# A change to a kernel

A Trainium2 kernel in Tile. Each change is traced through the code before it is run; then its result is given, and at the end why.

## The inputs

From the reference program:

~~~python
D_MODEL = 1024
BATCH = 1
SEQ = 256
DEPTH = 1
N_MIXERS = 3
CONF_CONV_WIDTH = 31
POOL_WINDOWS = (2, 4, 8, 16)
POOL_GROUPS = len(POOL_WINDOWS)
POOL_GROUP_DIM = D_MODEL // POOL_GROUPS
SHORT_CONV_WIDTH = 3
FFN_CONV_WIDTH = 3
D_FF = 2816
RMS_EPS = 1e-6
LN_EPS = 1e-5
N_A = (DEPTH + N_MIXERS - 1) // N_MIXERS
N_B = (DEPTH + N_MIXERS - 2) // N_MIXERS
N_C = (DEPTH + N_MIXERS - 3) // N_MIXERS
DEPTH_2 = 2
CHUNK = 64
N_MEM = 256
HEAD_DIM = 64
MIX_WIDTH = (D_MODEL * 3) // 4
N_MIX_HEADS = MIX_WIDTH // HEAD_DIM
MEM_WIDTH = D_MODEL - MIX_WIDTH
N_MEM_HEADS = MEM_WIDTH // HEAD_DIM
DECAY_LORA = 64
AAA_LORA = 64
GATE_LORA = 128
Q_BLOCK = 128
N_MIXERS_2 = 2
N_RWKV = (DEPTH_2 + 1) // 2
N_SB = DEPTH_2 // 2
ALPHA = (2 * DEPTH_2) ** 0.25
BETA = (8 * DEPTH_2) ** -0.25
LNX_EPS = 64e-5
RWKV_SHIFT = 3 * MIX_WIDTH + DECAY_LORA + AAA_LORA + GATE_LORA
RWKV_IN = RWKV_SHIFT + MEM_WIDTH
SB_IN = 3 * MIX_WIDTH + MEM_WIDTH
_drawn_inputs = setup_inputs
def setup_inputs(seed=0):
    out = dict(first_inputs(seed))
    for name, value in second_inputs(seed + 1).items():
        if name != "x":
            out[name + "_2"] = value
    return out
def setup_inputs(seed=0):
    import zlib
    import numpy as np
    out = dict(_drawn_inputs(seed))
    spreads = {}
    factors = {'norm_pre_mix': 3.3,
     'norm_post_mix': 3.123,
     'norm_post_ffn': 3.879,
     'a_pw1_b': 7.69,
     'a_dw_b': 4.049,
     'a_ln_g': 2.985,
     'a_ln_b': 8.0,
     'a_pw2_b': 5.195,
     'f_dw_b': 6.976,
     'rwkv_w_up_2': 8.0,
     'rwkv_k_k_2': 4.919,
     'rwkv_k_a_2': 2.982,
     'rwkv_lnx_g_2': 8.0,
     'rwkv_lnx_b_2': 8.0}
    for name, (base, spread) in spreads.items():
        noise = np.random.default_rng([zlib.crc32(name.encode()), seed]).standard_normal(out[name].shape)
        drawn = base * np.exp(spread * noise) if base else spread * noise
        out[name] = __import__('jax').numpy.asarray(drawn.astype(out[name].dtype))
    for name, factor in factors.items():
        out[name] = (out[name] * factor).astype(out[name].dtype)
    return out
~~~

## The kernel

This version passes the check below. Parts that the changes do not touch are left out, as marked.

~~~python
from contextlib import ExitStack
import numpy as np
import concourse.bass as bass
import concourse.tile as tile
from concourse import mybir
F32 = mybir.dt.float32
F32R = mybir.dt.float32r
AF = mybir.ActivationFunctionType
ALU = mybir.AluOpType
AX = mybir.AxisListType
PSUM = bass.MemoryType.PSUM
P = 128
T = 256
KD = 8
NF = 22
HD = 64
NP = 6
CW = 31
UNIT = 1024
# ... lines 20 to 27 left out
CONV_ORDER = [4, 5, 0, 1, 2, 3, 6, 7]
# ... lines 29 to 33 left out
ALPHA = 4.0 ** 0.25
RMS_EPS = 1e-6
LN_EPS = 1e-5
# ... lines 37 to 89 left out
def lay_out(inp, parts=ALL):
# ... lines 91 to 102 left out
    def square(w, first=0):
# ... lines 104 to 139 left out
    for i in range(2):
        for n in (1, 2):
# ... lines 142 to 146 left out
            if n == 1 and i == 1 and "sb" in parts:
                sb = inp["sb_w_in_2"][0]
# ... lines 149 to 160 left out
class Stream:
# ... lines 162 to 168 left out
        self.raw, self.parts = {}, {}
# ... lines 170 to 172 left out
            t = b.wraw.tile([P, 2 * UNIT], F32, name="wraw", tag="wraw")
# ... lines 174 to 177 left out
        for _ in range(self.n_split, upto):
# ... lines 179 to 184 left out
    def split_hi(self):
        b = self.b
        i, h = divmod(self.n_split + len(self.half), 2)
        if i >= len(self.chunks):
            return
        self.load(i + 1)
        raw = self.raw[i][:, h * UNIT:(h + 1) * UNIT]
        hi = b.whi.tile([P, UNIT], F32R, name="whi", tag="whi")
        b.nc.scalar.copy(out=hi, in_=raw)
        self.half.append((raw, hi))
    def split_lo(self):
        if not self.half:
            return
        b = self.b
        raw, hi = self.half.pop(0)
        lo = b.wlo.tile([P, UNIT], F32R, name="wlo", tag="wlo")
        b.nc.vector.tensor_tensor(out=lo, in0=raw, in1=hi.bitcast(F32), op=ALU.subtract)
        self.parts[self.n_split] = (hi, lo)
        self.n_split += 1
        if self.n_split % 2 == 0:
            i = self.n_split // 2 - 1
            self.raw.pop(i)
            self.load(i + 1 + b.RAW)
    def take(self, ahead=True):
        u = self.n_use
        self.split(u + 1 + (self.b.LEAD if ahead else 0))
        self.n_use += 1
        return self.parts.pop(u)
class Builder:
    RAW = 3
# ... lines 215 to 221 stand in the diff
        self.npool = 0
        e = ctx.enter_context
        self.const = e(tc.tile_pool(name="const", bufs=1))
        self.wraw = e(tc.tile_pool(name="wraw", bufs=self.RAW))
        self.whi = e(tc.tile_pool(name="whi", bufs=self.LEAD + 3))
        self.wlo = e(tc.tile_pool(name="wlo", bufs=self.LEAD + 2))
        self.act = e(tc.tile_pool(name="act", bufs=1))
        self.ps_gu = e(tc.tile_pool(name="ps_gu", bufs=2, space=PSUM))
        self.xr = self.act.tile([P, KD, T], F32, name="xr")
        self.open_x()
        self.ys = self.act.tile([P, KD, 2, T], F32, name="ys")
        self.fillers = None
        self.bg = []
        self.pre = None
    def mark(self, name):
        pass
    def open_x(self):
# ... lines 239 to 246 stand in the diff
    def k(self, name):
        if name == "ident":
            return self.head[:, HEAD:]
        o, n = COFF[name]
        return self.cst[:, o:o + n]
    def pool(self, name, space=None, bufs=1, **kw):
        if space is not None:
            kw["space"] = space
        self.npool += 1
        return self.tc.tile_pool(name=f"{name}{self.npool}", bufs=bufs, reuse_waits="tile", **kw)
    def enter_dense(self, tmp=True):
        self.dense = ExitStack()
        self.ps_st = self.dense.enter_context(self.pool("ps_st", PSUM))
        self.ps_acc = self.dense.enter_context(self.pool("ps_acc", PSUM))
        if tmp:
            self.open_tmp()
    def open_tmp(self):
        self.tmp = self.dense.enter_context(self.pool("tmp", None, 2, side="right"))
    def leave_dense(self):
        self.dense.close()
    def gu_tile(self):
        return self.ps_gu.tile([P, 2, T], F32, name="gu", tag="gu")
    def acc_tile(self, i):
        return self.ps_acc.tile([P, 2, T], F32, name=f"acc{i}", tag=f"acc{i}")
# ... lines 271 to 277 left out
        for _ in range(n):
# ... lines 279 to 286 left out
        for _ in range(n):
# ... lines 288 to 294 left out
    def mm_lo(self, out, wl, x, start):
        self.nc.tensor.matmul(out, lhsT=wl, rhs=x[:, 0, :], start=start, stop=False,
                              skip_group_check=True)
    def mm3(self, out, wh, wl, x, start, stop):
        mm = self.nc.tensor.matmul
        mm(out, lhsT=wh, rhs=x[:, 0, :], start=start, stop=False, skip_group_check=True)
        mm(out, lhsT=wh, rhs=x[:, 1, :], start=False, stop=False, skip_group_check=True)
        self.mm_lo(out, wl, x, False)
    def mm_wide(self, bank, wh, wl, x, start, stop):
        self.mm_lo(bank[:, 0, :], wl, x, start)
        self.nc.tensor.matmul(bank, lhsT=wh, rhs=x, start=False, stop=stop, skip_group_check=True)
    def gemm_out(self, ps, x):
        for _ in self.gemm_out_parts(ps, x):
            pass
    def gemm_out_parts(self, ps, x):
        wh, wl = self.stream.take()
        for k in range(KD):
            c = slice(k * P, k * P + P)
            self.mm3(ps, wh[:, c], wl[:, c], x[:, k], k == 0, k == KD - 1)
            if k % 2 and k < KD - 1:
                yield 0.66, 1.1 if k == 1 else 0.0, 0.0
    def gemm_wide(self, bank, x):
        wh, wl = self.stream.take()
        for k in range(KD):
# ... lines 319 to 324 stand in the diff
            c = slice(k * P, k * P + P)
            for q in range(3):
                for i, (wh, wl) in enumerate(ws):
# ... lines 328 to 333 stand in the diff
            c = slice(k * P, k * P + P)
            for bank, (_, wl) in zip(banks, ws):
                self.mm_lo(bank[:, 0, :], wl[:, c], x[:, k], k == 0)
            for bank, (wh, _) in zip(banks, ws):
                self.nc.tensor.matmul(bank, lhsT=wh[:, c], rhs=x[:, k], start=False, stop=k == KD - 1,
                                      skip_group_check=True)
    def gemm_tok(self, ps, x, u):
        mm = self.nc.tensor.matmul
        wh, wl = self.stream.take()
        for m in range(4):
            k = 4 * u + m
            c = slice(m * T, m * T + T)
            for i in range(2):
                t = slice(i * P, i * P + P)
                mm(ps[:, i, :], lhsT=x[:, k, 0, t], rhs=wh[:, c], start=k == 0 and i == 0, stop=False,
                   skip_group_check=True)
                mm(ps[:, i, :], lhsT=x[:, k, 0, t], rhs=wl[:, c], start=False, stop=False,
                   skip_group_check=True)
                mm(ps[:, i, :], lhsT=x[:, k, 1, t], rhs=wh[:, c], start=False, stop=k == KD - 1,
                   skip_group_check=True)
            yield
    def gemm_acc(self, acc, x, first):
        for _ in self.gemm_acc_parts(acc, x, first):
            pass
    def gemm_acc_parts(self, acc, x, first):
        wh, wl = self.stream.take()
        for o in range(KD):
            c = slice(o * P, o * P + P)
# ... lines 362 to 368 stand in the diff
                     i == self.NT - 1)
        ws = [self.stream.take(False) for _ in range(2)]
        n = self.NT - 1
        for i0, i1 in ((0, n), (n, n + 1)):
            for b in range(2):
                for i in range(i0, i1):
                    for o in range(2):
                        tile(ws[b], b, o, i)
                if b == 0:
                    self.stream.split_hi()
        self.stream.split_hi()
        self.stream.split_lo()
# ... lines 381 to 387 stand in the diff
        ws = [self.stream.take(False) for _ in range(2)]
        self.stream.split_hi()
        for k in (4, 6, 5, 7):
            b, o = divmod(k, 2)
            for i in range(self.NT):
# ... lines 393 to 399 stand in the diff
                st.sum(4, 5, "dve")
                st.sum(6, 7, "dve")
                st.sum(5, 6, None)
# ... lines 403 to 409 stand in the diff
            for i in range(KD - self.NT):
# ... lines 411 to 466 stand in the diff
            self.stream.split_lo()
        unit(0, 0, 6)
        parts = st.finish_parts(eps, func)
        next(parts)
        unit(0, 6, 8)
# ... lines 472 to 497 stand in the diff
        self.nc.scalar.copy(out=hi, in_=src)
        self.nc.vector.tensor_tensor(out=lo, in0=src, in1=hi.bitcast(F32), op=ALU.subtract)
    def setup(self):
        nc = self.nc
        c = self.const
        first = "first" in self.parts
        x = self.xr.rearrange("p k t -> p (k t)")
        if first:
# ... lines 506 to 514 left out
        if first:
# ... lines 516 to 523 left out
        self.preload(AF.Silu if first else AF.Sqrt)
        self.epst = {}
        for e in (RMS_EPS, LN_EPS, 4 * LN_EPS):
# ... lines 527 to 537 left out
    def ln_out(self, bc, g, b):
# ... lines 539 to 547 left out
        for i, (k0, k1) in enumerate(groups):
            norm(i, 1)
            for k in range(k0, k1):
                nc.scalar.activation(out=(self.xr if self.last else self.xh)[:, k, :],
                                     in_=self.ys[:, k, 0, :], func=AF.Identity,
                                     scale=g[:, k:k + 1], bias=b[:, k:k + 1])
# ... lines 554 to 564 left out
    def rms_scale(self, bc, src, pairs=None):
        nc = self.nc
        for k0, k1 in pairs or self.apply_tiles():
# ... lines 568 to 583 left out
    def mod_load(self, n):
        for i in range(self.n_mod, min(self.n_mod + n, 48)):
            raw = self.modp.tile([P, UNIT], F32, name="mraw", tag="mraw")
# ... lines 587 to 598 left out
    def open_memory(self):
# ... lines 600 to 602 left out
        mp = self.memp.enter_context(self.pool("memp"))
# ... lines 604 to 614 left out
        self.nc.scalar.copy(out=self.memk, in_=self.mem_ps[0])
        self.nc.scalar.copy(out=self.memv, in_=self.mem_ps[1])
# ... lines 617 to 624 left out
    def ffn(self, conv, st, on_tile, li=None):
        self.mark("ffn")
        with self.pool("ffn") as self.fp:
# ... lines 628 to 637 left out
            def banks(j):
# ... lines 639 to 649 left out
            first = [banks(n), banks(n + 1)]
            (self.gemm_outs if conv else self.gemm_wides)(first[0] + first[1], self.xx)
            for j, bk in enumerate(first):
# ... lines 653 to 655 left out
            for j in range(n + 2, NF):
                bk = banks(j)
                for o in range(2):
                    if conv:
                        self.gemm_out(bk[0][:, o, :], self.xx)
                    else:
                        self.gemm_wide(bk[o], self.xx)
                    advance()
                gate(j, bk)
            self.mark("down")
            self.preload(AF.Sqrt)
            if li is not None:
                self.raw_gains(li)
            i = 0
            for o in range(KD):
                acc = self.acc_tile(o % 4)
                for j in range(NF):
                    if i % 8 == 0:
                        wh, wl = self.stream.take()
                    c = slice(i % 8 * P, i % 8 * P + P)
                    self.mm_wide(acc, wh[:, c], wl[:, c], hs[j], j == 0, j == NF - 1)
                    i += 1
                    if o == 0 and j in (4, 8):
                        advance()
# ... lines 680 to 686 stand in the diff
    def wide_gate(self, banks, j, hh, hl):
        nc = self.nc
        lows = self.fp.tile([P, 2, T], F32, name="lows", tag="lows", bufs=2)
        gs = self.fp.tile([P, 2, T], F32, name="gs", tag="gs", bufs=2)
        g, u = gs[:, 0, :], gs[:, 1, :]
        nc.scalar.copy(out=lows[:, 0, :], in_=banks[0][:, 1, :])
        nc.vector.tensor_tensor(out=g, in0=banks[0][:, 0, :], in1=lows[:, 0, :], op=ALU.add)
        nc.scalar.copy(out=lows[:, 1, :], in_=banks[1][:, 1, :])
        nc.scalar.activation(out=g, in_=g, func=AF.Silu)
        yield
        nc.vector.tensor_tensor(out=u, in0=banks[1][:, 0, :], in1=lows[:, 1, :], op=ALU.add)
        nc.vector.tensor_tensor(out=u, in0=u, in1=g, op=ALU.mult)
        nc.scalar.copy(out=hh, in_=u)
        yield
        nc.vector.tensor_tensor(out=hl, in0=u, in1=hh.bitcast(F32), op=ALU.subtract)
    def pre_gate(self, pre, hh, hl):
        nc = self.nc
        g, u = pre
        nc.scalar.activation(out=g, in_=g, func=AF.Silu)
        yield
        nc.vector.tensor_tensor(out=u, in0=u, in1=g, op=ALU.mult)
        nc.scalar.copy(out=hh, in_=u)
        yield
        nc.vector.tensor_tensor(out=hl, in0=u, in1=hh.bitcast(F32), op=ALU.subtract)
    def conv_gate(self, banks, j, hh, hl):
        nc = self.nc
        gu, = banks
        sg, h = u = [self.fp.tile([P, T], F32, name=f"u{i}", tag=f"u{i}", bufs=2) for i in range(2)]
        for i in range(2):
            f = j + i * NF
            nc.scalar.activation(out=u[i], in_=gu[:, i, :], func=AF.Identity,
                                 scale=self.vec("f_dw_w", 2 * 2 * NF + f), bias=self.vec("f_dw_b", f))
# ... lines 719 to 727 left out
        nc.scalar.copy(out=hh, in_=h)
# ... lines 729 to 740 left out
    def pointwise_conv(self, cp):
# ... lines 742 to 763 left out
        def add(i, j, n):
            nc.vector.tensor_tensor(out=sq[:, i:i + n, :], in0=sq[:, i:i + n, :], in1=sq[:, j:j + n, :],
                                    op=ALU.add)
# ... lines 767 to 771 left out
        st, bc = (self.ps_st.tile([P, 2, T], F32, name=nm, tag=nm) for nm in ("st", "bc"))
# ... lines 773 to 799 left out
        nc.scalar.copy(out=rms, in_=bc[:, 0, :])
# ... lines 801 to 808 left out
        bias = self.const.tile([P, 2, KD], F32, name="sbias")
# ... lines 810 to 813 left out
        order = CONV_ORDER
        npe, ndv = N_PE_CONV, KD - N_PE_CONV
        first = [j for j in order if j >= ndv]
        banks = [self.acc_tile(i) for i in range(4)] + [self.gu_tile(), self.gu_tile()] + [
            self.ps_st.tile([P, 2, T], F32, name=nm, tag=nm) for nm in ("st", "bc")]
# ... lines 819 to 871 left out
        st = Norm(self, True)
# ... lines 873 to 891 left out
            def first():
                nc.vector.tensor_scalar(out=y, in0=ups[j][:, 0:T], scalar1=self.vec("a_dw_w", j),
                                        scalar2=self.vec("a_dw_b", j), op0=ALU.mult, op1=ALU.add)
# ... lines 895 to 924 left out
        slot = sum(c for c, _ in self.bg) / (4 * npe)
        sh[first[0]] = shifts(first[0])
        done = []
        for n, j in enumerate(first):
# ... lines 929 to 944 left out
            nc.scalar.activation(out=self.ys[:, j, 0, :], in_=cv, func=AF.Identity,
                                 bias=self.vec("a_dw_b", j))
# ... lines 947 to 952 left out
    def pointwise_out(self, st, later):
# ... lines 954 to 956 left out
        for _ in range(CV[1]):
            self.stream.split_lo()
        bc = st.finish(LN_EPS, AF.Silu, False)
# ... lines 960 to 967 left out
        for i, (k0, k1) in enumerate(groups):
            norm(i, 1)
            for k in range(k0, k1):
                nc.scalar.activation(out=self.ys[:, k, 0, :], in_=self.ys[:, k, 0, :], func=AF.Silu,
                                     scale=self.vec("a_ln_g", k), bias=self.vec("a_ln_b", k))
# ... lines 973 to 978 left out
        st = Norm(self, False)
        def on_tiles(k0, k1, ps):
# ... lines 981 to 996 left out
        bc = st.finish(RMS_EPS, None, fill=fill[:2])
        st = Norm(self, False)
        for k0, k1 in self.rms_scale(bc, self.ys[:, :, 0, :]):
# ... lines 1000 to 1002 left out
        bc = st.finish(RMS_EPS, AF.Silu, fill=fill[2:])
        for k0, k1 in self.rms_scale(bc, self.xr):
# ... lines 1005 to 1011 left out
    def conv_ffn(self):
        nc = self.nc
        self.mod_later(20, 24)
        st = Norm(self, False, 1)
# ... lines 1016 to 1019 left out
        self.ffn(True, st, on_tile)
# ... lines 1021 to 1025 left out
        self.mark("ffn norm")
        bc = st.finish(RMS_EPS, AF.Silu)
        for k0, k1 in self.rms_scale(bc, self.ys[:, :, 0, :]):
            self.rms_add(k0, k1, gg)
            self.split_act(self.xh[:, k0:k1, :], self.xl[:, k0:k1, :], self.xr[:, k0:k1, :])
    def residual(self, scale):
        def on_tiles(k0, k1, ps):
            self.nc.vector.scalar_tensor_tensor(out=self.ys[:, k0:k1, 0, :], in0=self.xr[:, k0:k1, :],
                                                scalar=scale, in1=ps, op0=ALU.mult, op1=ALU.add)
        return on_tiles
    def ln_end(self, st, eps, li, func):
        bc = st.finish(eps, func)
        self.ln_out(bc, self.vec("ln_g_2", li * 8, 8), self.vec("ln_b_2", li * 8, 8))
    def swiglu_ln(self, li, func):
        st = Norm(self, True, 1)
        def on_tile(k, ps):
            y = self.ys[:, k, 0, :]
            self.nc.vector.scalar_tensor_tensor(out=y, in0=self.xr[:, k, :], scalar=2 * ALPHA,
                                                in1=ps[:, 1, :], op0=ALU.mult, op1=ALU.add)
            self.nc.vector.tensor_tensor(out=y, in0=ps[:, 0, :], in1=y, op=ALU.add)
        self.last = li == 5
        self.ffn(False, st, on_tile, None if self.last else li)
        self.mark("ffn norm")
# ... lines 1049 to 1066 stand in the diff
    def build(self):
        nc = self.nc
        self.need_mem = "rwkv" in self.parts or "sb" in self.parts
        self.last = False
        self.stream = Stream(self, self.chunks())
        with self.tc.manual_schedule():
            self.mark("setup")
            if "first" in self.parts:
                with self.pool("modp", None, 5) as self.modp:
# ... lines 1076 to 1083 left out
                    self.enter_dense()
                    self.conformer()
                    self.conv_ffn()
            else:
                self.setup()
                self.stream.load(self.RAW)
                self.enter_dense()
                self.open_memory()
                self.pump(1000)
                self.close_memory()
# ... lines 1094 to 1109 stand in the diff
            self.xpool.close()
class Norm:
    def __init__(self, b, mean, late=2):
        self.b, self.mean, self.late, self.n = b, mean, late, 0
        self.q = 0 if mean else 1
        self.sums = {}
        self.rest = []
    def square(self, k0, k1, src=None):
        b = self.b
        y = b.ys[:, k0:k1, 0, :] if src is None else src
        b.nc.scalar.activation(out=b.ys[:, k0:k1, 1, :], in_=y, func=AF.Square)
    def sum(self, k0, k1, eng):
        b, q = self.b, self.q
        for k in range(k0, k1):
            t = b.ys[:, k]
            self.n += 1
            if eng is None or self.n > KD - self.late:
# ... lines 1127 to 1129 left out
            else:
                prev, out = self.sums[eng]
                if out is None:
                    out = b.tmp.tile([P, 2, T], F32, name="nsum", tag=f"nsum{len(self.sums)}", bufs=1)
# ... lines 1134 to 1136 left out
    def add(self, k0, k1, src=None, eng="pool"):
        self.square(k0, k1, src)
        self.sum(k0, k1, eng)
# ... lines 1140 to 1143 left out
    def finish(self, eps, func, ahead=True, fill=(0, 0)):
        b = self.b
        parts = self.finish_parts(eps, func)
# ... lines 1147 to 1150 left out
        bc = next(parts)
        b.fill(fill[1], b.WARM)
        return bc
    def finish_parts(self, eps, func):
        b, nc = self.b, self.b.nc
        assert self.n == KD
        st = b.ps_st.tile([P, 2, 2], F32, name="st", tag="st")
# ... lines 1158 to 1182 left out
        bc = b.ps_st.tile([P, 2, T], F32, name="bc", tag="bc")
# ... lines 1184 to 1191 left out
class Mixer:
# ... lines 1193 to 1199 left out
    def ps(self):
        return self.pr.tile([P, 512], F32, name="r", tag="r")
    def acquire(self, *names):
        while not all(self.free[n] for n in names):
# ... lines 1204 to 1209 left out
    def add(self, gen, prio=1):
        self.tasks.append([prio, self.now, gen])
        self.tasks.sort(key=lambda t: t[0])
# ... lines 1213 to 1222 left out
    def weave(self, main):
# ... lines 1224 to 1226 left out
        while self.tasks:
            order = list(self.tasks)
# ... lines 1229 to 1256 left out
    def mem_attention(self, tl, spot):
        nc, b, mp = self.nc, self.b, self.mp
# ... lines 1259 to 1261 left out
        for h in range(2):
# ... lines 1263 to 1273 left out
            for a in range(2):
                nc.scalar.activation(out=ex[a], in_=sc[:, a, :], func=AF.Exp, scale=0.125,
                                     bias=nmx[:, a:a + 1], accum_out=sm[:, a:a + 1])
# ... lines 1277 to 1288 left out
            for m in range(2):
                nc.scalar.copy(out=pt[m], in_=tp[:, m, :])
# ... lines 1291 to 1296 left out
            nc.scalar.copy(out=spot[r, :], in_=out[r, :])
# ... lines 1298 to 1300 left out
    def mem_tile(self, name):
        return self.mp.tile([P, T], F32, name=name)
    def mem_done(self, tl, spot):
        pass
    def mem_split(self):
        b = self.b
        for tl in range(2):
            b.split_act(b.xh[:, 6 + tl, :], b.xl[:, 6 + tl, :], self.mem_out[tl])
class Rwkv(Mixer):
# ... lines 1310 to 1321 stand in the diff
                    self.weave(self.project())
# ... lines 1323 to 1329 stand in the diff
        t = mp.tile([P, n], F32, name="rst", bufs=2)
        nc.scalar.activation(out=t, in_=x, func=AF.Ln)
        nc.scalar.activation(out=y, in_=t, func=AF.Exp, scale=-0.5)
        yield
# ... lines 1334 to 1337 left out
    def shifted(self, z, ps, mu):
        nc, b = self.nc, self.b
        nc.scalar.activation(out=z, in_=ps, func=AF.Copy, scale=self.omm[:, mu:mu + 1])
        nc.vector.scalar_tensor_tensor(out=z[:, 1:], in0=ps[:, :T - 1], scalar=b.vec("rwkv_mu_2", mu),
# ... lines 1342 to 1367 stand in the diff
        self.decays = {}
        self.add(self.lora(lora, dwa), 3)
        self.add(self.decay(), 1)
# ... lines 1371 to 1383 stand in the diff
                yield 0.66, 0.0, 0.0
                yield from b.gemm_out_parts(gu[:, 1, :], b.xx)
            for q in range(2):
                self.shifted(z[:, q, :], gu[:, q, :], first + q)
            if first >= NP:
# ... lines 1389 to 1392 left out
        for g in range(3):
            gv = b.gu_tile()
            yield from b.gemm_out_parts(gv[:, 0, :], b.xx)
            yield 0.66, 0.0, 0.0
            yield from b.gemm_out_parts(gv[:, 1, :], b.xx)
            while self.n_prep <= g:
                yield
            if g == 2:
                self.late = gv
                continue
            for q in range(2):
                self.shifted(self.aa[:, 2 * g + q, :], gv[:, q, :], 12 + 2 * g + q)
            yield 0.66, 0.8, 0.0
    def lora(self, lora, dwa):
        nc, b = self.nc, self.b
        yield 0.0, 0.0, 3.0
        for g in range(3):
            for r, dst, bias in ((slice(0, HD), self.sgw, "rwkv_w0_2"),
                                 (slice(HD, P), self.aa, "rwkv_a0_2")):
                for p in (2 * g, 2 * g + 1):
# ... lines 1413 to 1415 left out
                    nc.scalar.activation(out=dst[:, p, :], in_=ps, func=AF.Sigmoid,
                                         bias=b.vec(bias, p))
# ... lines 1418 to 1456 left out
    def prepare(self, g, zk):
        nc, b, work, ch = self.nc, self.b, self.work, self.ch
        tt = nc.vector.tensor_tensor
        pairs = (2 * g, 2 * g + 1)
        sq = work("sqk", [2, T], 3)
        for q in range(2):
            nc.scalar.activation(out=sq[:, q, :], in_=zk[:, q, :], func=AF.Square,
                                 scale=b.vec("rwkv_k_k_2", pairs[q]))
# ... lines 1465 to 1479 left out
        for q in range(2):
            nc.scalar.activation(out=k2[:, q, :], in_=a2[:, q, :], func=AF.Identity,
                                 scale=b.vec("rwkv_k_a_2", pairs[q]),
                                 bias=self.omka[:, pairs[q]:pairs[q] + 1])
# ... lines 1484 to 1503 left out
        tt(out=ar[:, :, 0, 1:], in0=ch(kk)[:, :, 1:], in1=ar[:, :, 1, :HD - 1], op=ALU.mult)
        tt(out=ar[:, :, 1, :], in0=ch(zr), in1=ar[:, :, 1, :], op=ALU.mult)
        yield 0.0, 1.4, 0.0
        tt(out=kk, in0=kk, in1=a2, op=ALU.mult)
# ... lines 1508 to 1521 left out
        nc.scalar.copy(out=self.sgw[:, 2 * g:2 * g + 2, :].rearrange("p a t -> p (a t)"), in_=bp)
# ... lines 1523 to 1526 left out
        live = list(range(len(gens)))
# ... lines 1528 to 1550 left out
    def bank(self):
        if not self.scanning:
            return self.ps()
        return self.pr.tile([P, 512], F32, name="r", tag="r")
# ... lines 1555 to 1587 left out
        tt = nc.vector.tensor_tensor
# ... lines 1589 to 1615 left out
        tt(out=zo, in0=zo, in1=Y[:, :, 0:HD // 2], op=ALU.add)
# ... lines 1617 to 1632 left out
                def low(t):
                    return t.rearrange("p i (a z s) -> p i a z s", z=2, s=s)[:, :, :, 0, :]
# ... lines 1635 to 1652 left out
            xs = self.mp.tile([P, 2, HD], F32, name="xs", bufs=3)
# ... lines 1654 to 1702 left out
    def groups(self):
        nc, b = self.nc, self.b
        mm = nc.tensor.matmul
        tt = nc.vector.tensor_tensor
        R = range(3)
        def tiles(name, shape, n=3):
            return [self.mp.tile([P] + shape, F32, name=name, bufs=n) for _ in range(n)]
# ... lines 1710 to 1734 left out
        nc.scalar.copy(out=os_[0], in_=op[0])
        nc.vector.tensor_copy(out=os_[1], in_=op[1])
        nc.scalar.copy(out=os_[2], in_=op[2])
# ... lines 1738 to 1740 left out
        acc = [b.acc_tile(i) for i in range(4)]
# ... lines 1742 to 1766 left out
        def scale(g):
            rb = self.expand(e[g])
            gate[g] = b.ps_st.tile([P, 2, T], F32, name="gate", tag=("st", "bc")[g % 2])
            for q in range(2):
                p = 2 * g + q
                mm(gate[g][:, q, :], lhsT=self.lora_g[:, p * P:p * P + P], rhs=self.dg, start=True,
                   stop=True, skip_group_check=True)
            tt(out=os_[g], in0=os_[g], in1=rb, op=ALU.mult)
        def affine(g):
# ... lines 1776 to 1779 left out
            tt(out=os_[g], in0=os_[g], in1=gate[g], op=ALU.mult)
            nc.scalar.copy(out=b.xh[:, 2 * g:2 * g + 2, :], in_=os_[g])
        def low_part(g):
            k = slice(2 * g, 2 * g + 2)
            tt(out=b.xl[:, k, :], in0=os_[g], in1=b.xh[:, k, :].bitcast(F32), op=ALU.subtract)
        scale(0)
        scale(1)
        affine(0)
        scale(2)
# ... lines 1789 to 1795 left out
        return acc
class StickBreaking(Mixer):
    def run(self, li):
        b = self.b
        self.x = {}
        with b.pool("mix") as self.mp, b.pool("ps_z", PSUM, 4) as self.pz, \
                b.pool("ps_r", PSUM, 2) as self.pr:
            self.weave(self.project())
            b.dense = ExitStack()
# ... lines 1805 to 1812 stand in the diff
            return self.b.gu_tile().rearrange("p a t -> p (a t)")
        return self.pr.tile([P, 512], F32, name="r", tag="r")
    def tile(self, shape, dtype, name, tag):
        t = self.pz.tile([P, 512], dtype, name=name, tag="z")
        return t[:, :shape[1] * shape[2]].rearrange("p (a t) -> p a t", a=shape[1])
    def project(self):
        nc, b, mp = self.nc, self.b, self.mp
        sbc = mp.tile([P, 640], F32, name="sbc")
        nc.scalar.dma_start(out=sbc, in_=b.dr["consts_sb"])
        b.exp_and_log()
        self.sbk = {n: sbc[:, COFF[n][0]:sum(COFF[n])] for n, _ in CONSTS_SB}
        self.negones = mp.tile([P, P], F32, name="negones")
        nc.gpsimd.memset(self.negones, -1.0)
        ys = b.ys.rearrange("p k a t -> p (k a) t")
        self.V = ys[:, 0:6].rearrange("p (a f) t -> p a (f t)", a=2)
        self.os = ys[:, 6:12]
        self.mq = ys[:, 14:16]
        self.qk, self.n_val = {}, 0
        pre, b.pre = b.pre, None
# ... lines 1832 to 1844 stand in the diff
                yield from self.pair(i)
                continue
            gu = b.gu_tile()
            for u in range(2):
                list(b.gemm_tok(gu, b.xx, u))
                if u:
                    nc.scalar.copy(out=self.V[:, :, i * T:i * T + T], in_=gu)
                    self.n_val += 1
                yield 2.6, 1.1, 0.0
    def pair(self, p):
        b = self.b
        gu = b.gu_tile()
        yield from b.gemm_out_parts(gu[:, 0, :], b.xx)
        yield 0.66, 0.0, 0.0
        yield from b.gemm_out_parts(gu[:, 1, :], b.xx)
        self.queries(p, [gu[:, i, :] for i in range(2)])
        yield 0.66, 0.0, 0.0
    def queries(self, p, gu):
        nc, mp = self.nc, self.mp
        q = mp.tile([P, T], F32, name="q", bufs=3)
        k = mp.tile([P, T], F32, name="k", bufs=3)
        nc.scalar.mul(out=q, in_=gu[0], mul=0.125)
        nc.scalar.copy(out=k, in_=gu[1])
        self.qk[p] = (q, k)
# ... lines 1869 to 1875 left out
    def products(self):
# ... lines 1877 to 1879 left out
        self.acc = [p.tile([P, 2, T], F32, name="acc", tag=t)
# ... lines 1881 to 1932 left out
    def attend(self, z, e):
# ... lines 1934 to 1940 left out
        nc.vector.scalar_tensor_tensor(out=e, in0=z, scalar=0.0, in1=self.sbk["bias"], op0=ALU.min,
                                       op1=ALU.add)
        nc.scalar.activation(out=e, in_=e, func=AF.Exp)
    def values(self, p, prev):
# ... lines 1945 to 1955 left out
        nc.scalar.copy(out=self.os[:, p, :], in_=o)
        yield 1.3, 0.4, 0.6
        self.operand(p, self.os[:, p, :])
def build_kernel(tc, dr, out, parts=ALL):
    with ExitStack() as ctx:
        Builder(ctx, tc, dr, out, parts).build()
def kernel(**inputs):
# ... lines 1963 to 1969 stand in the diff
    with tile.TileContext(nc) as tc:
        build_kernel(tc, dr, out)
    r = run_bass_kernel_spmd(nc, [{f"in_{k}": a for k, a in arrays.items()}], core_ids=[0])
    y = r.results[0]["out"]
    y = y.reshape(P, KD, T).transpose(2, 1, 0).reshape(1, T, KD * P)
    return np.ascontiguousarray(y)
~~~

## The check

Each version is built for the chip and then run in the instruction-level simulator with its race detector on. The run must end, and the outputs must be finite and agree with the reference within bounds. A version can fail by a data race, a semaphore race, a deadlock, NaN or inf, wrong values, a read of memory that it has not written, or a refusal by the build. The simulator fills memory that was never written with NaN and refuses most reads of bytes that still belong to an earlier tile. Tile gives a tile its slot at its first write; tiles of one tag take their slots in the order in which the code first writes them, while other ready work may be reordered; a deadlock over slots is found when the kernel is built.

## Change 1, to the kernel above

~~~diff
--- before.py
+++ after.py
@@ -215,7 +215,7 @@
     LEAD = 4
     NT = 4
     WARM = 6
-    WARM0 = 12
+    WARM0 = 6
     def __init__(self, ctx, tc, dr, out, parts):
         self.tc, self.nc, self.dr, self.out = tc, tc.nc, dr, out
         self.parts = parts
@@ -239,8 +239,17 @@
         self.xpool = ExitStack()
         xp = self.xpool.enter_context(self.pool("x", side="right"))
         self.xx = xp.tile([P, KD, 2, T], F32R, name="xx")
-        self.zz = xp.tile([P, KD, 2, T + 2], F32R, name="zz")
         self.xh, self.xl = self.xx[:, :, 0, :], self.xx[:, :, 1, :]
+    def open_ahead(self):
+        self.ahead = ExitStack()
+        ap = self.ahead.enter_context(self.pool("ahead", side="right"))
+        self.zz = ap.tile([P, KD, 2, T + 2], F32R, name="zz")
+        self.pres = [ap.tile([P, T], F32, name=f"pre{i}") for i in range(4)]
+        self.rstd = ap.tile([P, T], F32, name="rstd")
+        self.shift = [ap.tile([P, T], F32, name=f"shift{i}") for i in range(2)]
+        self.wgb = [ap.tile([P, 2], F32, name=f"wgb{i}") for i in range(4)]
+    def close_ahead(self):
+        self.ahead.close()
     def vec(self, name, i=0, n=1):
         o = VOFF[name] + i
         return (self.head if o < HEAD else self.vecs)[:, o:o + n]
@@ -319,6 +328,9 @@
             c = slice(k * P, k * P + P)
             self.mm_wide(bank, wh[:, c], wl[:, c], x[:, k], k == 0, k == KD - 1)
     def gemm_outs(self, banks, x):
+        for _ in self.gemm_outs_parts(banks, x):
+            pass
+    def gemm_outs_parts(self, banks, x):
         mm = self.nc.tensor.matmul
         ws = [self.stream.take() for _ in range(2 * len(banks))]
         for k in range(KD):
@@ -328,6 +340,7 @@
                     mm(banks[i // 2][:, i % 2, :], lhsT=(wh, wl, wh)[q][:, c],
                        rhs=x[:, k, (0, 0, 1)[q], :], start=k == 0 and q == 0 and i % 2 == 0,
                        stop=k == KD - 1 and q == 2, skip_group_check=True)
+            yield 0.71 * len(banks), 0.0, 0.0
     def gemm_wides(self, banks, x):
         ws = [self.stream.take() for _ in banks]
         for k in range(KD):
@@ -362,7 +375,7 @@
             self.mm3(acc[o // 2][:, o % 2, :], wh[:, c], wl[:, c], x, first and o % 2 == 0, False)
             if o % 2:
                 yield 0.66, 0.0, 0.0
-    def gemm_tail(self, acc, xs, st, on_tiles, li=None):
+    def gemm_tail(self, acc, xs, st, on_tiles):
         def tile(w, b, o, i):
             c = slice((2 * i + o) * P, (2 * i + o) * P + P)
             self.mm3(acc[b][:, o, :], w[0][:, c], w[1][:, c], xs[i], False,
@@ -381,7 +394,6 @@
         for b in range(2):
             on_tiles(2 * b, 2 * b + 2, acc[b])
             st.square(2 * b, 2 * b + 2)
-            self.raw_operand(2 * b, 2 * b + 2, li)
             st.sum(2 * b, 2 * b + 2, "pool")
             if b == 0:
                 self.stream.split_lo()
@@ -393,7 +405,6 @@
                 tile(ws[b - 2], b, o, i)
             on_tiles(k, k + 1, acc[b][:, o:o + 1, :])
             st.square(k, k + 1)
-            self.raw_operand(k, k + 1, li)
             if k == 4:
                 self.stream.split_lo()
             elif k == 5:
@@ -403,7 +414,7 @@
                 st.merge()
         st.sum(7, 8, None)
         self.stream.split_lo()
-    def gemm_square(self, st, on_tiles, acc=None, x=None, li=None):
+    def gemm_square(self, st, on_tiles, acc=None, x=None):
         if acc is None:
             acc = [self.acc_tile(i) for i in range(4)]
             x = [self.xx[:, i] for i in range(KD)]
@@ -411,56 +422,53 @@
                 self.gemm_acc(acc, x.pop(0), i == 0)
                 if i in PUMPS:
                     self.pump(PUMPS[i])
-        self.gemm_tail(acc, x, st, on_tiles, li)
+        self.gemm_tail(acc, x, st, on_tiles)
     def ln_cols(self, li):
         return self.vec("ln_g_2", li * 8, 8), self.vec("ln_b_2", li * 8, 8)
     def raw_gains(self, li):
         for i, v in enumerate(self.ln_cols(li)):
             self.split_act(self.zz[:, :, 0, T + i], self.zz[:, :, 1, T + i], v)
-    def raw_operand(self, k0, k1, li):
-        if li is None:
-            return
-        g, _ = self.ln_cols(li)
-        for k in range(k0, k1):
-            y, zh, zl = self.ys[:, k, 0, :], self.zz[:, k, 0, :T], self.zz[:, k, 1, :T]
-            self.nc.scalar.activation(out=zh, in_=y, func=AF.Copy, scale=g[:, k:k + 1])
-            self.nc.vector.scalar_tensor_tensor(out=zl, in0=y, scalar=g[:, k:k + 1], in1=zh.bitcast(F32),
-                                                op0=ALU.mult, op1=ALU.subtract)
-    def ln_ahead(self, st, eps, li, func, banks):
+    def raw_operand(self, k, li):
+        g = self.ln_cols(li)[0][:, k:k + 1]
+        y, zh, zl = self.ys[:, k, 0, :], self.zz[:, k, 0, :T], self.zz[:, k, 1, :T]
+        self.nc.scalar.activation(out=zh, in_=y, func=AF.Copy, scale=g)
+        self.nc.vector.scalar_tensor_tensor(out=zl, in0=y, scalar=g, in1=zh.bitcast(F32), op0=ALU.mult,
+                                            op1=ALU.subtract)
+    def ln_ahead(self, st, eps, li, func):
         nc = self.nc
+        tt = nc.vector.tensor_tensor
         g, b = self.ln_cols(li)
         ws = [self.stream.take(False) for _ in range(4)]
-        order = (0, 1, 2, 3, 4, 6, 5, 7)
-        pre = [self.ys[:, i, 1, :] for i in range(4)]
-        rstd, tmp = self.ys[:, 4, 1, :], [self.ys[:, i, 1, :] for i in (6, 5)]
-        wgb = self.tmp.tile([P, 4, 2], F32, name="wgb", tag="wgb")
+        banks = [t.rearrange("p a t -> p (a t)")[:, :T + 2]
+                 for t in (self.gu_tile(), self.gu_tile(), self.acc_tile(0), self.acc_tile(1))]
+        pre, rstd = self.pres, self.rstd
         def unit(i, k0, k1):
             wh, wl = ws[i]
-            for j in range(k0, k1):
-                k = order[j]
+            for k in range(k0, k1):
                 c = slice(k * P, k * P + P)
-                self.mm3(banks[i], wh[:, c], wl[:, c], self.zz[:, k], j == 0, j == KD - 1)
-        def correct(i):
-            t = tmp[i % 2]
-            nc.scalar.copy(out=wgb[:, i, :], in_=banks[i][:, T:T + 2])
-            nc.scalar.activation(out=t, in_=bc[:, 1, :], func=AF.Identity, scale=wgb[:, i, 0:1],
-                                 bias=wgb[:, i, 1:2])
-            nc.vector.tensor_tensor(out=pre[i], in0=banks[i][:, :T], in1=rstd, op=ALU.mult)
-            nc.vector.tensor_tensor(out=pre[i], in0=pre[i], in1=t, op=ALU.add)
-        def apply(k0, k1):
-            y, x = self.ys[:, k0:k1, 0, :], self.xr[:, k0:k1, :]
+                self.mm3(banks[i], wh[:, c], wl[:, c], self.zz[:, k], k == 0, k == KD - 1)
+        def shift(i):
+            w, t = self.wgb[i], self.shift[i % 2]
+            nc.scalar.copy(out=w, in_=banks[i][:, T:T + 2])
+            nc.scalar.activation(out=t, in_=bc[:, 1, :], func=AF.Identity, scale=w[:, 0:1], bias=w[:, 1:2])
+        def scale(i):
+            tt(out=pre[i], in0=banks[i][:, :T], in1=rstd, op=ALU.mult)
+        def add(i):
+            tt(out=pre[i], in0=pre[i], in1=self.shift[i % 2], op=ALU.add)
+        def normal(k0, k1):
+            y = self.ys[:, k0:k1, 0, :]
             for q in range(2):
-                nc.vector.tensor_tensor(out=y, in0=y, in1=bc[:, q:q + 1, :].to_broadcast([P, k1 - k0, T]),
-                                        op=ALU.add if q else ALU.mult)
+                tt(out=y, in0=y, in1=bc[:, q:q + 1, :].to_broadcast([P, k1 - k0, T]),
+                   op=ALU.add if q else ALU.mult)
             for k in range(k0, k1):
                 nc.scalar.activation(out=self.xh[:, k, :], in_=self.ys[:, k, 0, :], func=AF.Identity,
                                      scale=g[:, k:k + 1], bias=b[:, k:k + 1])
-                e = nc.vector if k < 2 else nc.gpsimd
-                e.tensor_scalar(out=self.xr[:, k, :], in0=self.ys[:, k, 0, :], scalar1=g[:, k:k + 1],
-                                scalar2=b[:, k:k + 1], op0=ALU.mult, op1=ALU.add)
+                (nc.vector if k < 2 else nc.gpsimd).tensor_scalar(
+                    out=self.xr[:, k, :], in0=self.ys[:, k, 0, :], scalar1=g[:, k:k + 1],
+                    scalar2=b[:, k:k + 1], op0=ALU.mult, op1=ALU.add)
         def low(k0, k1):
-            nc.vector.tensor_tensor(out=self.xl[:, k0:k1, :], in0=self.xr[:, k0:k1, :],
-                                    in1=self.xh[:, k0:k1, :].bitcast(F32), op=ALU.subtract)
+            tt(out=self.xl[:, k0:k1, :], in0=self.xr[:, k0:k1, :],
+               in1=self.xh[:, k0:k1, :].bitcast(F32), op=ALU.subtract)
         for _ in range(2):
             self.stream.split_hi()
         for _ in range(2):
@@ -472,26 +480,34 @@
         unit(1, 0, 3)
         bc = next(parts)
         unit(1, 3, 8)
-        self.stream.split_hi()
-        self.stream.split_lo()
-        nc.scalar.copy(out=rstd, in_=bc[:, 0, :])
-        apply(0, 1)
-        low(0, 1)
-        correct(0)
         unit(2, 0, 8)
         unit(3, 0, 8)
-        correct(1)
-        apply(1, 2)
+        nc.scalar.copy(out=rstd, in_=bc[:, 0, :])
+        normal(0, 1)
+        shift(0)
+        scale(0)
+        low(0, 1)
+        add(0)
+        for _ in range(2):
+            self.stream.split_hi()
+        for _ in range(2):
+            self.stream.split_lo()
+        normal(1, 2)
+        shift(1)
+        scale(1)
         low(1, 2)
-        self.stream.split_hi()
-        apply(2, 4)
-        self.stream.split_lo()
+        add(1)
+        normal(2, 4)
+        shift(2)
+        normal(4, 6)
         low(2, 4)
-        apply(4, 6)
-        correct(2)
+        scale(2)
+        add(2)
+        shift(3)
+        normal(6, 8)
         low(4, 6)
-        apply(6, 8)
-        correct(3)
+        scale(3)
+        add(3)
         low(6, 8)
         self.pre = pre
     def split_act(self, hi, lo, src):
@@ -680,7 +696,7 @@
                 on_tile(o, acc)
                 st.square(o, o + 1)
                 if li is not None:
-                    self.raw_operand(o, o + 1, li)
+                    self.raw_operand(o, li)
                 st.sum(o, o + 1, "pool")
                 if o < KD - 1:
                     self.pump(3.0)
@@ -1049,18 +1065,14 @@
         if self.last:
             self.ln_end(st, 4 * LN_EPS, li, func)
         else:
-            self.ln_ahead(st, 4 * LN_EPS, li, func, self.raw_banks(self.acc_tile))
-    def mixer_ln(self, li, acc, x, bank):
+            self.ln_ahead(st, 4 * LN_EPS, li, func)
+    def mixer_ln(self, li, acc, x):
         st = Norm(self, True)
         self.preload(AF.Sqrt)
         self.mark("wout")
-        self.raw_gains(li)
-        self.gemm_square(st, self.residual(ALPHA), acc, x, li)
+        self.gemm_square(st, self.residual(ALPHA), acc, x)
         self.mark("mix norm")
-        self.ln_ahead(st, LN_EPS, li, AF.Silu, self.raw_banks(bank))
-    def raw_banks(self, bank):
-        return [t.rearrange("p a t -> p (a t)")[:, :T + 2]
-                for t in (self.gu_tile(), self.gu_tile(), bank(0), bank(1))]
+        self.ln_end(st, LN_EPS, li, AF.Silu)
     def chunks(self):
         w = self.dr["w"]
         return [w[i] for i in range(w.shape[0])]
@@ -1094,16 +1106,17 @@
                 for b in range(4):
                     self.split_act(self.xh[:, 2 * b:2 * b + 2, :], self.xl[:, 2 * b:2 * b + 2, :],
                                    self.xr[:, 2 * b:2 * b + 2, :])
-            for layer in range(2):
-                mix = ("rwkv", "sb")[layer]
-                if f"ffn{1 + 2 * layer}" in self.parts:
-                    self.swiglu_ln(3 * layer, None if layer else AF.Sigmoid)
-                if mix in self.parts:
+            for li in range(6):
+                if li in (1, 4):
                     self.leave_dense()
-                    self.mark(mix)
-                    (StickBreaking if layer else Rwkv)(self).run(3 * layer + 1)
-                if f"ffn{2 + 2 * layer}" in self.parts:
-                    self.swiglu_ln(3 * layer + 2, AF.Silu)
+                    self.mark("mixer")
+                    (StickBreaking if li == 4 else Rwkv)(self).run(li)
+                    continue
+                if li in (0, 2):
+                    self.leave_dense()
+                    self.open_ahead()
+                    self.enter_dense()
+                self.swiglu_ln(li, (AF.Sigmoid, None, AF.Silu, None)[li] if li < 4 else AF.Silu)
             self.leave_dense()
             if not self.last:
                 nc.sync.dma_start(out=self.out, in_=self.xr.rearrange("p k t -> p (k t)"))
@@ -1310,12 +1323,14 @@
     FILL = 0.22
     def ps(self):
         self.n_ps += 1
-        return (self.pr, self.po)[self.n_ps % 2].tile([P, 512], F32, name="r", tag="r")
+        return (self.pr, self.po)[0 if self.early else self.n_ps % 2].tile(
+            [P, 512], F32, name="r", tag="r")
     def run(self, li):
         b = self.b
-        self.n_ps = 0
+        self.n_ps, self.early = 0, False
         self.ready, self.grams = {}, set()
         with b.pool("keep") as self.keep:
+            self.first()
             with ExitStack() as self.psum:
                 self.pr, self.po = (self.psum.enter_context(b.pool(n, PSUM, 3)) for n in ("ps_r", "ps_o"))
                 with b.pool("mix") as self.mp:
@@ -1323,7 +1338,7 @@
                 with b.pool("mix") as self.mp:
                     acc = self.groups()
             b.open_tmp()
-            b.mixer_ln(li, acc, [b.xx[:, k] for k in range(2, NP)], b.acc_tile)
+            b.mixer_ln(li, acc, [b.xx[:, k] for k in range(2, NP)])
     def rsqrt(self, x, n):
         nc, mp = self.nc, self.mp
         y = mp.tile([P, n], F32, name="rsy", bufs=2)
@@ -1342,26 +1357,30 @@
                                        in1=z[:, 1:], op0=ALU.mult, op1=ALU.add)
     def work(self, name, shape, bufs=1, tag=None):
         return self.mp.tile([P] + shape, F32, name=name, tag=tag or name, bufs=bufs)
-    def project(self):
-        nc, b, mp = self.nc, self.b, self.mp
+    def first(self):
+        nc, b = self.nc, self.b
         self.omm = self.keep.tile([P, 20], F32, name="omm")
         nc.vector.tensor_scalar(out=self.omm, in0=b.vec("rwkv_mu_2", 0, 20), scalar1=-1.0,
                                 scalar2=1.0, op0=ALU.mult, op1=ALU.add)
+        ys = b.ys.rearrange("p k a t -> p (k a) t")
+        self.sgw, self.aa, self.dwa, self.dg = ys[:, 0:NP], ys[:, NP:2 * NP], ys[:, 12], ys[:, 13]
+        self.mq = ys[:, 14:16]
+        pre, b.pre = b.pre, None
+        self.shifted(self.dwa, pre[0], 18)
+        self.shifted(self.dg, pre[1], 19)
+        for i in range(2):
+            nc.scalar.copy(out=self.mq[:, i, :], in_=pre[2 + i])
+        b.close_ahead()
+    def project(self):
+        nc, b, mp = self.nc, self.b, self.mp
         self.omka = mp.tile([P, NP], F32, name="omka")
         nc.vector.tensor_scalar(out=self.omka, in0=b.vec("rwkv_k_a_2", 0, NP), scalar1=-1.0,
                                 scalar2=1.0, op0=ALU.mult, op1=ALU.add)
-        ys = b.ys.rearrange("p k a t -> p (k a) t")
+        dwa = self.dwa
         lora = self.work("lora", [768])
         nc.scalar.dma_start(out=lora, in_=b.dr["lora"][:, :768])
         self.lora_g = self.keep.tile([P, 768], F32, name="lora_g")
         nc.scalar.dma_start(out=self.lora_g, in_=b.dr["lora"][:, 768:])
-        self.sgw, self.aa, dwa, self.dg = ys[:, 0:NP], ys[:, NP:2 * NP], ys[:, 12], ys[:, 13]
-        self.mq = ys[:, 14:16]
-        pre, b.pre = b.pre, None
-        self.shifted(dwa, pre[0], 18)
-        self.shifted(self.dg, pre[1], 19)
-        for i in range(2):
-            nc.scalar.copy(out=self.mq[:, i, :], in_=pre[2 + i])
         nc.scalar.activation(out=dwa[:HD], in_=dwa[:HD], func=AF.Tanh)
         nc.scalar.activation(out=self.dg, in_=self.dg, func=AF.Sigmoid)
         self.n_lora, self.n_prep = 0, 0
@@ -1371,13 +1390,15 @@
         for tl, spot in enumerate((dwa, self.mq[:, 0, :])):
             self.add(self.mem_attention(tl, spot), 4)
         self.zr = {}
-        early = [b.gu_tile() for _ in range(2)]
-        b.gemm_outs(early, b.xx)
+        early = [self.po.tile([P, 2, T], F32, name="early", tag="r") for _ in range(2)]
+        self.early = True
+        yield from b.gemm_outs_parts(early, b.xx)
         for n, (name, g) in enumerate(RWKV_PAIRS):
             first = RWKV_FIRST[name] + 2 * g
             z = self.work(name, [2, T], 3)
             if n < 2:
                 gu = early[n]
+                self.early = n == 0
             else:
                 gu = b.gu_tile()
                 yield from b.gemm_out_parts(gu[:, 0, :], b.xx)
@@ -1805,8 +1826,7 @@
             b.ps_st = self
             with b.dense:
                 b.open_tmp()
-                b.mixer_ln(li, self.acc, [self.x[k] for k in range(2, NP)], lambda i: self.pr.tile(
-                    [P, 2, T], F32, name="raw", tag="r"))
+                b.mixer_ln(li, self.acc, [self.x[k] for k in range(2, NP)])
         b.enter_dense()
     def ps(self):
         if self.main_done:
@@ -1832,13 +1852,14 @@
         for i in range(2):
             nc.scalar.copy(out=self.mq[:, i, :], in_=pre[i])
         self.queries(0, pre[2:])
-        early = [b.gu_tile() for _ in range(2)]
-        b.gemm_outs(early, b.xx)
-        for n in range(2):
-            self.queries(n + 1, [early[n][:, i, :] for i in range(2)])
+        b.close_ahead()
         self.add(self.attention(), 1)
         for tl in range(2):
             self.add(self.mem_attention(tl, ys[:, 12 + tl]), SB_MEM)
+        early = [b.gu_tile() for _ in range(2)]
+        yield from b.gemm_outs_parts(early, b.xx)
+        for n in range(2):
+            self.queries(n + 1, [early[n][:, i, :] for i in range(2)])
         self.mem_go = True
         for kind, i in SB_ORDER[2:]:
             if kind == "p":
@@ -1963,7 +1984,7 @@
     import concourse.bacc as bacc
     from concourse.bass_utils import run_bass_kernel_spmd
     arrays = lay_out({k: np.asarray(v) for k, v in inputs.items()})
-    nc = bacc.Bacc("TRN2", target_bir_lowering=False, num_devices=1, dynamic_dma_scratch_size=1024)
+    nc = bacc.Bacc("TRN2", target_bir_lowering=False, num_devices=1)
     dr = {k: nc.dram_tensor(f"in_{k}", a.shape, mybir.dt.from_np(a.dtype), kind="ExternalInput").ap()
           for k, a in arrays.items()}
     out = nc.dram_tensor("out", (P, KD * T), F32, kind="ExternalOutput").ap()
~~~

### Trace

1. The hunks, in order.
 - `WARM0` goes from 12 to 6.
 - `open_x` loses `zz`. A new right-side pool "ahead" holds `zz` (8·2·258·4 = 16512 B), four `pre`, `rstd`, two `shift` (7 KiB together) and four `wgb`.
 - `gemm_outs` becomes a drain of the generator `gemm_outs_parts`, which yields after each k.
 - `gemm_tail` and `gemm_square` lose `li` and their `raw_operand` calls.
 - `ln_ahead` makes its own banks (two gu, acc0, acc1) and issues its work in a new order.
 - `mixer_ln` now ends in `ln_end`.
 - `build` loops over `li` and opens "ahead" at 0 and 2.
 - `Rwkv` gets `first()`. Its `early` banks move from gu to `po`, and `ps()` keeps to `pr` while `self.early` is set.
 - Both `project` methods now run the early product as `yield from`.
 - `dynamic_dma_scratch_size=1024` is dropped.

2. Pool nesting. At li 0 and 2, `leave_dense` closes tmp, "ahead" opens, and tmp opens over it. At li 1 and 4, `leave_dense` closes tmp again, leaving "ahead" on top of the right side, and `close_ahead` pops it in `first()` or in StickBreaking's `project`. At li 3, "ahead" is still open from li 2. At li 5, `self.last` makes `li` None in `ffn`, so no `zz` is touched. All printed uses of `zz` fall between open and close.

3. Do the layer arguments agree? Old calls were (0, Sigmoid), run(1), (2, Silu), (3, None), run(4), (5, Silu). The tuple gives Sigmoid at 0, Silu at 2, None at 3; li 5 gets Silu. These are identical.

4. Is `pre` ever stale or missing? `ln_ahead` sets it at li 0, 2 and 3; li 1, 3 and 4 consume it. At li 2 and 5 there is none, as at li 0. The choice inside `ffn` is on left-out lines, but li 0 already enters it without `pre`. The stream still gives the same units in order; `gemm_wides` takes four with the same `k * P` columns.

5. Operands of `ln_ahead`. `shift(i)` writes `wgb[i]` from columns T:T+2, then `shift[i % 2]` from `bc[:, 1]`. `scale` reads one PSUM tensor and `rstd` in SBUF; `add` reads `shift[i % 2]`. Trip 0 writes shift[0], and `add(0)` reads it before `shift(2)` rewrites it; `shift(3)` follows `add(1)` in the same way. GpSimd touches `ys`, `xr` and the columns of `g` and `b`, all in SBUF, as it must because the Trainium skill's PSUM page bars it from PSUM. Banks: gu 2 + acc 4 + st, bc = 8. Nothing is left open here.

6. PSUM in Rwkv: pr 3 + po 3 + gu 2 = 8 banks. `early` holds two of po's three slots. `self.early` keeps `ps()` on pr until n = 1, where it becomes False; `shifted` then reads early[1] with no yield in between. A po slot request after that point finds its reader already written in the code. That closes the po question.

7. Space. "ahead" adds 23.7 KiB where 16.1 KiB stood, and scratch grows by 15 KiB; the mixers lose `zz` after the early part. The constant tiles and several ffn tiles are left out, so no total can be formed.

8. Weight slots in `gemm_outs_parts`. The line `ws = [self.stream.take() for _ in range(2 * len(banks))]` takes four units with look-ahead. `take` calls `split(u + 1 + LEAD)` with LEAD 4. On entry `ln_ahead` has used four units and split four more, so with u0 the next unit, n_split = u0+4. Take 1 splits to u0+5, take 2 to u0+6, take 3 to u0+7, take 4 to u0+8. Units u0..u0+7 are then written before the first matmul of u0. `whi` has LEAD+3 = 7 slots, so hi of u0+7 must reuse u0's slot. `wlo` has LEAD+2 = 6, so lo of u0+6 and u0+7 must reuse the slots of u0 and u0+1.

9. When do those slots come free? u0's hi and lo are read at k = 0, ..., 4, ..., 7; the last read is at k = 7, q = 2. So the ScalarE copy for hi of u0+7 and the VectorE subtract for lo of u0+6 wait until the end of the whole early product. In the old form all 96 matmuls follow directly on TensorE, and they need only units u0..u0+3, already written; the two engines stall and then resume.

10. Does the new form keep that? It yields after each k: k = 0, then other tasks, k = 1, and so on up to k = 7. `Rwkv.project` has already added `lora`, `decay` and two `mem_attention` tasks. The switch in `ps()` exists for tasks taking PSUM in this very window. The skill's PSUM page gives the ScalarE and VectorE queues as strict FIFO, and TensorE matmuls run in program order.

11. Trace of `lora` in that window. The inputs (tanh of `dwa`) are issued before the takes, so they complete. Each of its twelve products puts a matmul in a `ps()` tile, then a Sigmoid on ScalarE. That Sigmoid stands behind the copy for hi of u0+7 in ScalarE's queue. With only pr's three slots, the fourth `ps()` matmul needs a Sigmoid to finish. That matmul stands on TensorE before the k = 7 matmuls that would free u0's slot. The result is a cycle: TensorE waits for ScalarE, ScalarE for TensorE.

12. What could break the cycle? One escape is that the weave starts none of these before k = 7; its selection lines are left out, but eight yields of 1.42 each with zeros in the other two places invite filling. The other is reordering of ready ScalarE work past the waiting copy. The code runs under `manual_schedule()` and places many `split_hi` and `split_lo` calls by hand, which points to order kept as written. Other woven products, such as `gemm_out_parts`, take one unit: hi of u..u+5, six hi tiles in seven slots, so they never block on themselves.

13. StickBreaking weaves its early product too: `attention()` is added before the early generator and pair 0's queries are ready, while `mem_go` holds `mem_attention` back. Its ScalarE and VectorE work would queue behind the same splits.

14. Weighing. Nesting, banks, operands and indices close; space cannot be formed. The fault met first would be the wait cycle between weight slots and woven tasks, at Rwkv's early product. It rests on tasks being emitted before k = 7 and on queue order as written, neither fully printed. A deadlock is the likeliest failure, with passing a serious alternative.

Verdict before the run: it deadlocks (chance of passing: 45 in 100).

### Result

The version deadlocked.

~~~text
DeadlockException: Deadlock detected!
Tile whi_6110 (needed by I-6111, InstTensorCopy from kernel.py::193) is waiting for a slot of tag 'whi' (without tag= or offset=, a tile's tag is its name) of pool 'whi' (bufs=7); all of that tag's slots are held by whi_5846, whi_5878, whi_5880, whi_6018, whi_6020, whi_6100, whi_6104.
Tile wlo_6112 (needed by I-6113, InstTensorTensor from kernel.py::201) is waiting for a slot of tag 'wlo' (without tag= or offset=, a tile's tag is its name) of pool 'wlo' (bufs=6); all of that tag's slots are held by wlo_5882, wlo_5884, wlo_6022, wlo_6024, wlo_6102, wlo_6106.
Tile r_6189 (needed by I-6190, InstMatmult from kernel.py::1435) is waiting for a slot of tag 'r' (without tag= or offset=, a tile's tag is its name) of pool 'ps_r15' (bufs=3); all of that tag's slots are held by r_6168, r_6171, r_6186.
Tile wraw_6118 (needed by I-6119, InstDMACopy from kernel.py::174) is waiting for a slot of tag 'wraw' (without tag= or offset=, a tile's tag is its name) of pool 'wraw' (bufs=3); all of that tag's slots are held by wraw_5886, wraw_6026, wraw_6108.
If the tiles on a line above must be live at the same time, raise bufs= for their tag or give some of them another tag.
  line 1991, in kernel: with tile.TileContext(nc) as tc:
~~~

## Trying a fix

Steps 8 to 11 found it: `whi_6110`, the eighth hi tile, finds seven slots held; `wlo_6112` finds six. `r_6189`, a woven matmul into `ps_r15`, fits step 11's stall ahead of k = 7. A repair can take the four units without look-ahead.

~~~diff
--- before.py
+++ after.py
@@ -333,5 +333,5 @@
     def gemm_outs_parts(self, banks, x):
         mm = self.nc.tensor.matmul
-        ws = [self.stream.take() for _ in range(2 * len(banks))]
+        ws = [self.stream.take(False) for _ in range(2 * len(banks))]
         for k in range(KD):
             c = slice(k * P, k * P + P)
~~~

On entry at both mixers four units are split, so four takes without look-ahead write no new tile: nothing waits for the early product inside it. The next `take` splits five units, after every early matmul stands in the code, and fits seven and six slots. The same line serves StickBreaking and the conv feed-forward. What remains is that woven tasks share three `pr` slots while `self.early` holds, and later faults that the deadlock may have hidden. Chance of passing: 77 in 100.

The patched version passed the check.

The run confirms that the early product builds without the look-ahead, and that three `pr` slots suffice for the woven tasks; the patched version was not run on a chip. It cures the fault. It gives up splitting ahead during the product, also in `ffn`, where the drained `gemm_outs` is not woven. A flag could keep the look-ahead there. That four units are already split on entry rests partly on left-out lines.

## Why change 1 failed

A tile that reuses a slot waits for the last use of the tile that held it. The matmuls that free these weight slots come at the end of the product, and the printed `yield 0.71 * len(banks), 0.0, 0.0` lets other tasks be written before them. Before the change the 96 matmuls were written straight after the takes, with no task between them, so a full set of slots only delayed the splits.

On a chip. The build stops while the instructions are being ordered, so no program exists and nothing reaches a chip.

The trace in hindsight. The forecast was right. Steps 8 to 11 decided it, and the three `pr` slots that step 11 counts are among those reported as held.

False: step 7, "23.7 KiB": 16512 B, 7 KiB and four `wgb` of 8 B make 23712 B, about 23.2 KiB.

Step 11's `lora` is borne out: the waiting matmul is at line 1435, and the hunks above it add 21 lines, so it is line 1414 of the first listing, which is left out but lies inside `lora`. Step 12's remark on `gemm_out_parts` stands: it takes one unit at a time, and the patched version keeps it. Its two escapes did not prevent the deadlock. Step 13's product in StickBreaking was not reached; the patched line is in the shared generator, so it covers that product too. Step 7's space doubt did not stop the patched version.

To carry over. When a straight run of matmuls becomes a generator that yields to other tasks, count the slots its look-ahead has asked for before the first yield. If any of them can only come free after one of its yields, check whether the woven tasks need an engine queued behind that request.
